# A change to a kernel

A Trainium2 kernel in raw Bass. Each change is traced through the code before it is run; then its result is given, and at the end why.

## The inputs

From the reference program:

~~~python
D_MODEL = 1024
BATCH = 1
SEQ = 256
DEPTH = 2
N_MIXERS = 2
N_RET = (DEPTH + 1) // 2
N_LRU = DEPTH // 2
RET_HEADS = D_MODEL // 256
RET_DK = 256
RET_DV = 2 * RET_DK
RET_QK_W = RET_HEADS * RET_DK
RET_V_W = RET_HEADS * RET_DV
RET_CHUNK = 128
ROPE_BASE = 10000.0
LRU_WIDTH = 1536
LRU_BLOCK = 256
LRU_BLOCKS = LRU_WIDTH // LRU_BLOCK
LRU_CONV = 4
LRU_C = 8.0
D_FF = ((8 * D_MODEL // 3 + 255) // 256) * 256
NORM_EPS = 1e-6
DEPTH_2 = 1
GRID_W = 64
CTX_LEN = 256
D_SSD = D_MODEL
SSD_HEADDIM = 64
SSD_HEADS = D_SSD // SSD_HEADDIM
SSD_GROUPS = 4
SSD_HEADS_PER_GROUP = SSD_HEADS // SSD_GROUPS
SSD_STATE = 128
CONV_W = 5
CHUNK = 128
CONV_DIM = D_SSD + 2 * SSD_GROUPS * SSD_STATE
D_FOURIER = D_MODEL // 2
FOURIER_GROUPS = 4
FOURIER_CH = D_FOURIER // FOURIER_GROUPS
D_MIX = D_SSD + D_FOURIER
D_PROJ = D_SSD + CONV_DIM + 2 * SSD_HEADS + D_FOURIER
N_EXPERT_GROUPS = 4
EXPERTS_PER_GROUP = 8
N_EXPERTS = N_EXPERT_GROUPS * EXPERTS_PER_GROUP
TOP_K_INNER = 2
def setup_inputs(seed=0):
    out = dict(first_inputs(seed))
    for name, value in second_inputs(seed + 1).items():
        if name != "x":
            out[name + "_2"] = value
    return out
def setup_inputs(seed=0):
    import zlib
    import numpy as np
    out = dict(_drawn_inputs(seed))
    spreads = {}
    factors = {'lru_gate_b': 14.461,
     'ctx_2': 4.232,
     'norm1_2': 2.885,
     'conv_b_2': 8.0,
     'd_skip_2': 200.0,
     'ssd_norm_2': 3.546,
     'b_rg_2': 21.957,
     'b_re_2': 18.345,
     'norm2_2': 3.251}
    for name, (base, spread) in spreads.items():
        noise = np.random.default_rng([zlib.crc32(name.encode()), seed]).standard_normal(out[name].shape)
        drawn = base * np.exp(spread * noise) if base else spread * noise
        out[name] = jnp.asarray(drawn.astype(out[name].dtype))
    for name, factor in factors.items():
        out[name] = (out[name] * factor).astype(out[name].dtype)
    return out
~~~

## The kernel

This version passes the check below. Parts that the changes do not touch are left out, as marked.

~~~python
from contextlib import ExitStack
import numpy as np
import concourse.bass as bass
from concourse import mybir
F32 = mybir.dt.float32
I32 = mybir.dt.int32
ALU = mybir.AluOpType
ACT = mybir.ActivationFunctionType
AX_X = mybir.AxisListType.X
P = 128
T = 256
D = 1024
KD = D // P
EPS = 1e-6
HEADS, DK, DV = 4, 256, 512
KV = HEADS * DV // P
LW = 1536
KL = LW // P
LCONV = 4
LPAD = LCONV - 1
FF = 2816
KF = FF // P
SH, SP_, SG_, SN = 16, 64, 4, 128
KX, KB = D // P, SG_ * SN // P
CONV = 5
CPAD = CONV // 2
ND = 2 * SH
FG = 4
NG, NJ, FE = 4, 8, 512
NE = NG * NJ
KE = FE // P
CAP = 64
UNIT = 4096
BPU = UNIT // P
RING = 6
ROT = 6
STAT, MODB = 6, 7
_VEC = [("norm_g", 8 * KD), ("lconv_w", LCONV * KL), ("lconv_b", KL), ("lgate_b", 2 * KL), ("a_param", KL),
# ... lines 39 to 45 left out
NVEC = _n
STREAM = [("mod", 0, 2), ("ret_q", 0, 2), ("ret_k", 0, 2), ("ret_g", 0, 4), ("ret_v", 0, 4), ("ret_out", 0, 4),
# ... lines 48 to 56 left out
DENSE = _n
EXPERT_UNITS = 3 * NE
BODY = 12
TILE, _seq = {}, []
def _tiles(name, n):
    _seq.extend((name, i) for i in range(n))
# ... lines 63 to 78 left out
TURN_LAG = 3
# ... lines 80 to 92 left out
def head_order():
    yield "cb", 0
    yield "row", 0
    yield "row", 1
    for h in range(SH):
        if h + 2 < SH:
            if (h + 2) % 4 == 0:
                yield "cb", (h + 2) // 4
            yield "row", h + 2
        yield "y", h
# ... lines 103 to 113 left out
def two_blocks(nc, a, out):
    ctx = ExitStack()
    with ctx:
        def sb(name, shape, dt=F32):
            return ctx.enter_context(nc.sbuf_tensor(name, shape, dt))
        def sem(name):
            return ctx.enter_context(nc.semaphore(name))
        ps = ctx.enter_context(nc.psum_tensor("ps", [P, 8, 512], F32))
        ring = [sb(f"ring{s}", [P, UNIT]) for s in range(RING)]
        X = sb("X", [P, KD, T])
# ... lines 124 to 139 left out
        HM = sb("HM", [P, 2 * KD, T])
        SQ = sb("SQ", [P, KD, T])
        work = sb("work", [P, 13888])
        H, M = HM[:, 0:KD, :], HM[:, KD:2 * KD, :]
# ... lines 144 to 146 left out
        def cut(v, *dims):
            if len(dims) == 1:
                return v
            if len(dims) == 2:
                return v.rearrange("p (a b) -> p a b", b=dims[1])
            return v.rearrange("p (a b c) -> p a b c", b=dims[1], c=dims[2])
        def at(off, *dims, of=None):
            return cut((work if of is None else of)[:, off:off + int(np.prod(dims))], *dims)
        def col(name, i=0, n=1, rows=P):
            return vec[0:rows, VOFF[name][0] + i:VOFF[name][0] + i + n]
# ... lines 157 to 171 left out
        def r_tiles(i, n=1):
            return M[:, i:i + n, :] if i < KD else lr_tail[:, i - KD:i - KD + n, :]
# ... lines 174 to 202 left out
        rt = at(704, 24, 64)
        S2, SGb, SGt = at(2240, 2, T), at(2752, 2, T), at(3264, 2, T)
        xg = at(3776, KD, P)
        gs, hs, hT = at(4800, FE), at(5312, FE), at(6848, KE, P)
# ... lines 207 to 211 left out
        s = {n: sem(n) for n in (
# ... lines 213 to 217 left out
            "m_ready", "even_head", "y_ready", "exp_arg", "exp_ready", "msk_ready", "route_ready", "moe_init",
            "eq_ready", "sel_ready", "gath_full", "xg_ready", "sc_full", "sc_free", "gu_full", "gs_ready",
            "hs_ready", "ht_full", "ht_ready", "y_full", "yp_ready", "out_done", "dve_step", "act_step")}
        def bank(t):
            return ps[:, t % ROT, :]
        def await_room(pe, t):
            if t >= ROT:
                pe.wait_ge(bank_read[t % ROT], t // ROT)
        def await_full(eng, t):
            eng.wait_ge(bank_full[t % ROT], t // ROT + 1)
        def await_read(eng, t):
            eng.wait_ge(bank_read[t % ROT], t // ROT + 1)
        NORMS = [("h", 0), ("x", 0), ("h", 1), ("x", 1), ("h", 2), ("x", 2), ("h", 3), ("x", 3), ("h", 4), ("h", 5),
                 ("h", 6), ("h", 7), ("h", 8)]
        def await_norm(eng, n):
            kind, i = NORMS[n]
            eng.wait_ge(s["h_ready"] if kind == "h" else s["x_ready"], (KD if kind == "h" else 4) * (i + 1))
# ... lines 235 to 243 left out
            def expert_round(r):
                with sp.Fori(0, EXPERT_UNITS // BODY) as b:
                    for j in range(BODY):
                        u = DENSE + j
                        sp.wait_ge(slot_used[u % RING], b * (BODY // RING) + r * (EXPERT_UNITS // RING) + u // RING)
                        sp.dma_start(ring[u % RING][:, :], a["experts"][bass.ds(b * BODY + j, 1)]
                                     .rearrange("u p n -> (u p) n")).then_inc(slot_full[u % RING], 16)
# ... lines 251 to 275 left out
        def _(pe):
            left = []
            def weights(name, i):
                u = UNIT_AT[name, i]
                pe.wait_ge(slot_full[u % RING], 16 * (u // RING + 1))
                if 0 < u < DENSE - 1:
                    left.append(slot_used[(u - 1) % RING])
                return ring[u % RING]
            def mm(o, l, r, start, stop, inc=None):
                i = pe.matmul(o, l, r, start=start, stop=stop)
                if left:
                    assert inc is None
                    i.then_inc(left.pop(), 1)
                elif inc is not None:
                    i.then_inc(inc, 1)
# ... lines 291 to 304 left out
            def modulation(i):
                w = weights("mod", i)
                if i == 0:
                    pe.wait_ge(s["csil_ready"], 1)
                for m in range(4):
                    for c in range(KD):
                        b = m * KD + c
                        mm(ps[:, MODB, (4 * i + m) * 2:(4 * i + m) * 2 + 2], w[:, b * P:(b + 1) * P], csil[:, c, :],
                           c == 0, c == KD - 1, s["mod_full"] if m == 3 and c == KD - 1 else None)
            def norm_sums(squares):
                for j in range(4):
                    squares(j)
                    for c in (2 * j, 2 * j + 1):
                        mm(ps[:, STAT, 0:T], ones[:, :], SQ[:, c, :], c == 0, c == KD - 1,
                           s["stats_full"] if c == KD - 1 else None)
            def squares_of_input(i):
                return lambda j: pe.wait_ge(s["sq_ready"], 4 * i + j + 1)
            def squares_of_tiles(name):
                return lambda j: await_read(pe, TILE[name, j])
            def h_tiles(i):
                return lambda c: pe.wait_ge(s["h_ready"], KD * i + c + 1)
            def turned(t, srcs, last=True):
                for n, src in enumerate(srcs):
                    i = pe.transpose(bank(t)[:, n * P:(n + 1) * P], src, ident[:, :])
                i.then_inc(bank_full[t % ROT], 1)
# ... lines 330 to 344 left out
            def scores(h):
                t = TILE[f"s{h}", 0]
                await_room(pe, t)
                pe.wait_ge(s["rope_done"], 4 + h + 1)
                for c in range(2):
                    mm(bank(t)[:, 0:T], k[:, 2 * h + c, 0:P], q[:, 2 * h + c, :], c == 0, c == 1)
                for c in range(2):
                    mm(bank(t)[:, T:T + P], k[:, 2 * h + c, P:T], q[:, 2 * h + c, P:T], c == 0, c == 1,
                       bank_full[t % ROT] if c == 1 else None)
            def values(h):
                await_read(pe, TILE[f"s{h}", 0])
                await_read(pe, TILE["v", 2 * h + 1])
                t0, t1 = TILE[f"o{h}", 0], TILE[f"o{h}", 1]
                await_room(pe, t0)
                mm(bank(t0), sT[:, h % 2, 0:P], v[:, 0, h * DV:(h + 1) * DV], True, True, bank_full[t0 % ROT])
                await_room(pe, t1)
                mm(bank(t1), sT[:, h % 2, P:T], v[:, 0, h * DV:(h + 1) * DV], True, False)
                mm(bank(t1), sT[:, h % 2, T:T + P], v[:, 1, h * DV:(h + 1) * DV], False, True, bank_full[t1 % ROT])
            def turn_head(h):
                for tau in range(2):
                    t = TILE[f"t{h}", tau]
                    await_room(pe, t)
                    await_read(pe, TILE[f"o{h}", tau])
                    turned(t, [on[:, (2 * h + tau) % 4, c * P:(c + 1) * P] for c in range(4)])
# ... lines 369 to 380 left out
            def ffn(layer, i):
                gemm(f"ffn_in{layer}", f"ffn_in{layer}", 2 * KF, KD, lambda c: H[:, c, :], h_tiles(i))
                gemm(f"ffn_out{layer}", f"ffn_out{layer}", KD, KF, lambda c: hidden[:, c, :],
                     lambda c: await_read(pe, TILE[f"ffn_in{layer}", c // 2 * 2 + 1]))
# ... lines 385 to 416 left out
            def turn(m):
                pe.wait_ge(s["wt_ready"], m + 1)
                t = TILE["turn", m]
                await_room(pe, t)
                blocks = [wctx[:, m % 2, 0:P], wctx[:, m % 2, P:T]]
                if m < KX:
                    blocks += [xs_lat[:, m, 0:P], xs_lat[:, m, P:T]]
                turned(t, blocks)
# ... lines 425 to 435 left out
                mm(bank(t)[0:ND, :], wdt[:, c, :], hcat[:, c, :], c == 0, c == KD - 1,
                   bank_full[t % ROT] if c == KD - 1 else None)
            for m in range(KB):
                gemm("ssd_c", "ssd_in", 1, KD, lambda c: hcat[:, c, T:2 * T], per=1, first_block=m * KD,
                     first_tile=KX + KB + m)
                if m < TURN_LAG:
                    turn(KX + KB - TURN_LAG + m)
            gemm("ssd_z", "ssd_z", KX, KD, lambda c: hcat[:, c, T:2 * T])
            gemm("ssd_f", "ssd_f", FG, KD, lambda c: hcat[:, c, T:2 * T])
            t = TILE["dt_tok", 0]
            await_room(pe, t)
            pe.wait_ge(s["dt_ready"], 1)
            for n, src in enumerate((a_lat[:, 0:P], a_lat[:, P:T], dtx[:, T:T + P], dtx[:, T + P:2 * T],
                                     dtx[:, 0:P], dtx[:, P:T])):
                i = pe.transpose(bank(t)[:, n * ND:(n + 1) * ND], src, ident[0:ND, 0:ND])
            i.then_inc(bank_full[t % ROT], 1)
            pe.wait_ge(s["xw_ready"], 4)
            await_read(pe, TILE["turn", KX + KB - 1])
            await_read(pe, TILE["turn", KX + KB - 2])
            for g in range(SG_):
                t = TILE["state", g]
                await_room(pe, t)
                for d in range(2):
                    for tau in range(2):
                        mm(bank(t)[:, d * 256:(d + 1) * 256], b_tok[:, tau, g * P:(g + 1) * P],
                           xw[:, 2 * d + tau, g * 256:(g + 1) * 256], tau == 0, tau == 1,
                           bank_full[t % ROT] if d == 1 and tau == 1 else None)
            pe.wait_ge(s["wt_ready"], KX + 2 * KB)
            for kind, i in head_order():
                if kind == "cb":
                    t = TILE["cb", i]
                    await_room(pe, t)
                    for j in range(2):
                        mm(bank(t)[:, j * T:(j + 1) * T], b_lat[:, i, j * P:(j + 1) * P], c_lat[:, i, :], True, True,
                           bank_full[t % ROT] if j == 1 else None)
                elif kind == "row":
                    t = TILE["row", i]
                    await_room(pe, t)
                    for d in range(2):
                        n = d * SH + i
                        mm(bank(t)[:, d * T:(d + 1) * T], ident[0:ND, n:n + 1].to_broadcast([ND, P]), a_lat[:, :], True,
                           True, bank_full[t % ROT] if d == 1 else None)
                else:
                    t = TILE["y", i // 2]
                    if i % 2 == 0:
                        await_room(pe, t)
                    if i == 0:
                        await_read(pe, TILE["state", 2])
                        await_read(pe, TILE["state", 3])
                    pe.wait_ge(s["m_ready"], i + 1)
                    rows = slice((i % 2) * SP_, (i % 2 + 1) * SP_)
                    xh = [xs_tok[:, 2 + j, i * SP_:(i + 1) * SP_] for j in range(2)]
                    dm, par = decm[:, i % 2], i % 2
                    state_of = h0[:, i // 4, :]
                    lo = (i % 4) * SP_
                    mm(bank(t)[rows, 0:T], xh[0], dm[:, 0, 0:T], True, False)
                    mm(bank(t)[rows, 0:P], xh[0], dm[:, 0, T:T + P], False, False)
                    mm(bank(t)[rows, P:T], xh[1], dm[:, 1, 0:P], False, False)
                    mm(bank(t)[rows, 0:T], xh[1], dm[:, 1, P:P + T], False, False)
                    mm(bank(t)[rows, 0:T], state_of[:, lo:lo + SP_], ce[:, par, 0:T], False, False)
                    mm(bank(t)[rows, 0:T], state_of[:, 256 + lo:256 + lo + SP_], ce[:, par, T:2 * T], False, True,
                       bank_full[t % ROT] if i % 2 == 1 else s["even_head"])
            def fourier(g):
                t = TILE["dft", 3 * g]
                await_room(pe, t)
                if g == 0:
                    await_read(pe, TILE["ssd_f", 1])
                    pe.wait_ge(s["ld_wfour"], 16)
                for tau in range(2):
                    mm(bank(t)[:, tau * 256:(tau + 1) * 256], mix[:, KX + g, tau * P:(tau + 1) * P], ccs, True, True,
                       bank_full[t % ROT] if tau == 1 else None)
                await_room(pe, t + 1)
                await_read(pe, t)
                for n, (tau, part, tab) in enumerate(((0, 0, clx), (1, 0, clx), (0, 1, slx), (1, 1, slx))):
                    lo = tau * 256 + part * P
                    mm(bank(t + 1)[:, 0:T], zz[:, g % 2, lo:lo + P], tab[:, tau, :], n == 0, n == 3,
                       bank_full[(t + 1) % ROT] if n == 3 else None)
                await_room(pe, t + 2)
                await_read(pe, t + 1)
                mm(bank(t + 2)[:, 0:T], wfour[:, g, :], spec[:, g % 2, :], True, True, bank_full[(t + 2) % ROT])
            fourier(0)
            norm_sums(squares_of_input(6))
            for g in range(1, FG):
                fourier(g)
            gemm("mix_out", "mix_out", KD, KX + FG, lambda c: mix[:, c, :],
                 lambda c: pe.wait_ge(s["h_ready"], KD * 6 + c + 1) if c < KX else await_read(pe, TILE["dft", 3 * (c - KX) + 2]))
            norm_sums(squares_of_input(7))
            pe.wait_ge(s["ld_route"], 16)
            pe.wait_ge(s["h_ready"], KD * 8)
            t = TILE["route", 0]
            for tau in range(2):
                for half in range(2):
                    tt = TILE["t_tok", 2 * tau + half]
                    await_room(pe, tt)
                    turned(tt, [H[:, 4 * half + c, tau * P:(tau + 1) * P] for c in range(4)])
            await_room(pe, t)
            for tau in range(2):
                for c in range(KD):
                    mm(bank(t)[:, tau * 64:tau * 64 + NG + NE], H[:, c, tau * P:(tau + 1) * P], wroute[:, c, :],
                       c == 0, c == KD - 1, bank_full[t % ROT] if tau == 1 and c == KD - 1 else None)
            t = TILE["route", 1]
            await_room(pe, t)
            pe.wait_ge(s["msk_ready"], 1)
            mm(bank(t)[:, 0:NE], upper[:, :], msk[:, 0, :], True, True)
            mm(bank(t)[:, NE:2 * NE], ones[:, :], msk[:, 0, :], True, False)
            mm(bank(t)[:, NE:2 * NE], upper[:, :], msk[:, 1, :], False, True)
            mm(bank(t)[:, 2 * NE:3 * NE], ones[:, :], msk[:, 0, :], True, False)
            mm(bank(t)[:, 2 * NE:3 * NE], ones[:, :], msk[:, 1, :], False, True, bank_full[t % ROT])
            for j in range(4):
                await_read(pe, TILE["t_tok", j])
            pe.wait_ge(s["route_ready"], 1)
            pe.wait_ge(s["moe_init"], 1)
            n_rounds = pe.value_load(rounds[0:1, 0:1], min_val=1, max_val=T // CAP)
            def scatter(use0, n0, par):
                for part in range(4):
                    pe.wait_ge(s["sc_free"], use0 + (n0 + part + 1))
                    for m in range(2):
                        c = 2 * part + m
                        i = pe.matmul(ps[:, 6 + (n0 + part) % 2, m * T:(m + 1) * T], yp[:, c * P:(c + 1) * P],
                                      SGt[:, par, :], start=True, stop=True)
                    i.then_inc(s["sc_full"], 1)
            def gather(par, count):
                pe.wait_ge(s["sel_ready"], count)
                for c in range(KD):
                    for tau in range(2):
                        i = pe.matmul(ps[:, 2 + c // 4, (c % 4) * P:(c % 4 + 1) * P],
                                      t_tok[:, tau, c * P:(c + 1) * P], S2[:, par, tau * P:(tau + 1) * P],
                                      start=tau == 0, stop=tau == 1)
                i.then_inc(s["gath_full"], 1)
            gather(0, 1)
            with pe.Fori(0, n_rounds) as r:
                with pe.Fori(0, EXPERT_UNITS // BODY) as b:
                    turns = r * (EXPERT_UNITS // BODY) + b
                    for par in range(2):
                        pair = turns * 2 + par
                        def expert_weights(j):
                            u = DENSE + 6 * par + j
                            pe.wait_ge(slot_full[u % RING], turns * (16 * BODY // RING) + 16 * (u // RING + 1))
                            left.append(slot_used[(u - 2) % RING])
                            return ring[u % RING]
                        pe.wait_ge(s["xg_ready"], pair * 2 + 2)
                        for up in range(2):
                            w = expert_weights(2 * up), expert_weights(2 * up + 1)
                            for c in range(KD):
                                for e in range(2):
                                    mm(ps[e * CAP:(e + 1) * CAP, up, :], xg[:, c, e * CAP:(e + 1) * CAP],
                                       w[e][:, c * FE:(c + 1) * FE], c == 0, c == KD - 1,
                                       s["gu_full"] if e == 1 and c == KD - 1 else None)
                        pe.wait_ge(s["sc_free"], turns * 10 + (5 * par + 1))
                        for tau in range(2):
                            i = pe.transpose(ps[:, 6 + 5 * par % 2, tau * P:(tau + 1) * P],
                                             SGb[:, par, tau * P:(tau + 1) * P], ident[:, :])
                        i.then_inc(s["sc_full"], 1)
                        gather(1 - par, pair + 2)
                        pe.wait_ge(s["hs_ready"], pair + 1)
                        for c in range(KE):
                            i = pe.transpose(ps[:, 0, c * P:(c + 1) * P], hs[:, c * P:(c + 1) * P], ident[:, :])
                        i.then_inc(s["ht_full"], 1)
                        pe.wait_ge(s["yp_ready"], pair + 1)
                        scatter(turns * 10, 5 * par + 1, 1 - par)
                        pe.wait_ge(s["ht_ready"], pair + 1)
                        w = expert_weights(4), expert_weights(5)
                        for c in range(KE):
                            for half in range(2):
                                for e in range(2):
                                    lo = c * D + half * 512
                                    mm(ps[e * CAP:(e + 1) * CAP, 4 + half, :], hT[:, c, e * CAP:(e + 1) * CAP],
                                       w[e][:, lo:lo + 512], c == 0, c == KE - 1,
                                       s["y_full"] if e == 1 and c == KE - 1 and half == 1 else None)
            pe.wait_ge(s["yp_ready"], n_rounds * (NE // 2) + 1)
            scatter(n_rounds * (5 * NE // 2), 0, 1)
            norm_sums(squares_of_input(8))
        @block.scalar
        def _(act):
            steps = [0]
            def fn(o, i, f, inc=None, **kw):
                x = act.activation(o, i, f, **kw)
                if inc is not None:
                    x.then_inc(inc, 1)
                return x
            def settle(x):
                x.then_inc(s["act_step"], 1)
                steps[0] += 1
                act.wait_ge(s["act_step"], steps[0])
            def read(t, o, f=ACT.Copy, cols=512, **kw):
                await_full(act, t)
                fn(o, bank(t)[:, 0:cols], f, bank_read[t % ROT], **kw)
            def pairs(v, j):
                return v[:, 2 * j:2 * j + 2, :].rearrange("p a b -> p (a b)")
            def squares(src, ready):
                for j in range(4):
                    ready(j)
                    fn(pairs(SQ, j), pairs(src, j), ACT.Square, s["sq_ready"])
            def inv_rms(n):
                act.wait_ge(s["stats_full"], n + 1)
                if n:
                    await_norm(act, n - 1)
                settle(fn(lnb[:, :], ps[:, STAT, 0:T], ACT.Ln, scale=1.0 / D, bias=col("eps")))
                fn(rstd[:, :], lnb[:, :], ACT.Exp, s["rstd_ready"], scale=-0.5)
            def mixer_out(name):
                for j in range(4):
                    t = TILE[name, j]
                    await_full(act, t)
                    fn(pairs(M, j), bank(t), ACT.Copy)
                    fn(pairs(SQ, j), bank(t), ACT.Square, bank_read[t % ROT])
            def x_after(i):
                return lambda j: act.wait_ge(s["x_ready"], 4 * i + j + 1)
            act.wait_ge(s["ld_vec"], 16)
            fn(csil[:, :, :].rearrange("p a b -> p (a b)"), col("c", 0, 2 * KD), ACT.Silu, s["csil_ready"])
            act.wait_ge(s["ld_x"], 16)
            squares(X, lambda j: None)
            inv_rms(0)
            act.wait_ge(s["lsp_dve"], 1)
            fn(lsp[:, 0, :], lsp[:, 0, :], ACT.Exp, s["lsp_act"], scale=-1.0)
            act.wait_ge(s["lsp_dve"], 2)
            fn(lsp[:, 2, :], lsp[:, 1, :], ACT.Ln, s["lsp_act"])
            for j in range(8):
                read(TILE["g", j], pairs(sg, j), ACT.Silu)
            for j in range(8):
                h, tau = divmod(j, 2)
                read(TILE["v", j], v[:, tau, h * DV:(h + 1) * DV])
            for j in range(2 * HEADS):
                act.wait_ge(s["omv_ready"], j + 1)
                settle(fn(oln[:, j:j + 1], omv[:, j, 1:2], ACT.Ln, bias=col("eps")))
                fn(ors[:, j:j + 1], oln[:, j:j + 1], ACT.Exp, s["ors_ready"], scale=-0.5)
            mixer_out("ret_out")
            inv_rms(1)
            squares(X, x_after(0))
            inv_rms(2)
            def ffn(layer):
                for j in range(KF // 2):
                    tg, tu = TILE[f"ffn_in{layer}", 2 * j], TILE[f"ffn_in{layer}", 2 * j + 1]
                    if j >= 2:
                        await_read(act, tu - 4)
                    read(tg, act2[:, j % 2, :], ACT.Silu)
                mixer_out(f"ffn_out{layer}")
            ffn(0)
            inv_rms(3)
            squares(X, x_after(1))
            inv_rms(4)
            act.wait_ge(s["pads_zero"], 1)
            for j in range(KL // 2):
                t = TILE["lru_u", j]
                await_full(act, t)
                fn(upad[:, 2 * j:2 * j + 2, LPAD:], cut(bank(t), 2, T), ACT.Copy, bank_read[t % ROT])
            for j in range(KL // 2):
                read(TILE["lru_y", j], pairs(gy, j), ACT.Gelu_apprx_tanh)
            for n in range(KL // 2):
                for gate in range(2):
                    t = TILE["lru_gate", 2 * n + gate]
                    await_full(act, t)
                    for m in range(2):
                        i = 2 * n + m
                        o = (r_tiles(i) if gate == 0 else li[:, i:i + 1, :]).rearrange("p a b -> p (a b)")
                        fn(o, bank(t)[:, m * T:(m + 1) * T], ACT.Sigmoid, bank_read[t % ROT] if m == 1 else None,
                           bias=col("lgate_b", gate * KL + i))
            act.wait_ge(s["lsp_dve"], 3)
            for n in range(3):
                for i in range(4 * n, 4 * n + 4):
                    if i == 0:
                        await_read(act, TILE["lru_gate", KL - 1])
                        await_read(act, TILE["lru_gate", KL - 2])
                    fn(la[:, i, :], r_tiles(i)[:, 0, :], ACT.Exp, s["a_ready"] if i % 4 == 3 else None,
                       scale=nsp8[:, i:i + 1])
            for n in range(3):
                act.wait_ge(s["a_ready"], n + 1)
                for i in range(4 * n, 4 * n + 4):
                    fn(r_tiles(i)[:, 0, :], r_tiles(i)[:, 0, :], ACT.Tanh, s["th_ready"] if i % 4 == 3 else None,
                       scale=sp8[:, i:i + 1])
            for n in range(3):
                act.wait_ge(s["lsq_arg"], n + 1)
                u4 = uc[:, 4 * n:4 * n + 4, :].rearrange("p a b -> p (a b)")
                fn(u4, u4, ACT.Sqrt, s["lsq_ready"])
            mixer_out("lru_out")
            inv_rms(5)
# ... lines 711 to 720 left out
            def padded(m):
                t = TILE["ssd_in", m]
                await_full(act, t)
                if m >= 3:
                    act.wait_ge(s["conv_ready"], m - 2)
                if m < KX + KB:
                    fn(pad3[:, m % 3, :, CPAD:CPAD + T], cut(bank(t), 2, T), ACT.Copy, bank_read[t % ROT])
                else:
                    fn(pad3[:, m % 3, 1, CPAD:CPAD + T], bank(t)[:, 0:T], ACT.Copy, bank_read[t % ROT])
            def silu_tile(m):
                act.wait_ge(s["conv_ready"], m + 1)
                o = xs_lat[:, m, :] if m < KX else b_lat[:, m - KX, :] if m < KX + KB else c_lat[:, m - KX - KB, :]
                if m < KX + KB:
                    fn(wctx[:, m % 2, :], conv2[:, m % 2, 0, :], ACT.Silu)
                fn(o, conv2[:, m % 2, 1, :], ACT.Silu, s["wt_ready"])
            def turned_tile(m):
                t = TILE["turn", m]
                await_full(act, t)
                if m < KX:
                    fn(xs_tok[:, :, m * P:(m + 1) * P], cut(bank(t), 4, P), ACT.Copy, bank_read[t % ROT])
                else:
                    g = m - KX
                    fn(b_tok[:, :, g * P:(g + 1) * P], cut(bank(t)[:, 0:T], 2, P), ACT.Copy, bank_read[t % ROT])
# ... lines 744 to 788 left out
            def fourier(g):
                t = TILE["dft", 3 * g]
                read(t, zz[:, g % 2, :])
                read(t + 1, spec[:, g % 2, :], cols=T)
                read(t + 2, mix[:, KX + g, :], cols=T)
# ... lines 794 to 808 left out
            def gathered(count):
                act.wait_ge(s["gath_full"], count)
                for half in range(2):
                    fn(xg[:, 4 * half:4 * half + 4, :].rearrange("p a b -> p (a b)"), ps[:, 2 + half, :], ACT.Copy,
                       s["xg_ready"])
            gathered(1)
            with act.Fori(0, n_rounds) as r:
                with act.Fori(0, EXPERT_UNITS // BODY) as b:
                    for par in range(2):
                        pair = r * (NE // 2) + b * 2 + par
                        act.wait_ge(s["gu_full"], pair * 2 + 1)
                        fn(gs, ps[:, 0, :], ACT.Silu, s["gs_ready"])
                        act.wait_ge(s["ht_full"], pair + 1)
                        fn(hT[:, :, :].rearrange("p a b -> p (a b)"), ps[:, 0, :], ACT.Copy, s["ht_ready"])
                        gathered(pair + 2)
                        act.wait_ge(s["y_full"], pair + 1)
                        fn(yp, ps[:, 4:6, :].rearrange("p a b -> p (a b)"), ACT.Copy, s["yp_ready"])
            squares(X, x_after(4))
            inv_rms(12)
        @block.vector
        def _(dve):
            steps = [0]
            def settle(x):
                x.then_inc(s["dve_step"], 1)
                steps[0] += 1
                dve.wait_ge(s["dve_step"], steps[0])
            def tt(o, x, y, op, inc=None):
                i = dve.tensor_tensor(out=o, in0=x, in1=y, op=op)
                if inc is not None:
                    i.then_inc(inc, 1)
                return i
            def ts(o, x, s1, op0, s2=None, op1=None, inc=None):
                i = dve.tensor_scalar(o, x, s1, s2, op0, op1) if op1 is not None else dve.tensor_scalar(o, x, s1, None, op0)
                if inc is not None:
                    i.then_inc(inc, 1)
                return i
            def stt(o, x, sc, y, op0, op1, inc=None):
                i = dve.scalar_tensor_tensor(out=o, in0=x, scalar=sc, in1=y, op0=op0, op1=op1)
                if inc is not None:
                    i.then_inc(inc, 1)
                return i
            MUL, ADD, SUB, MAX, EQ = ALU.mult, ALU.add, ALU.subtract, ALU.max, ALU.is_equal
            def log1p_end(e, w, l, x, o):
                settle(ts(w, w, 1.0, SUB))
                settle(stt(o, w, 0.0, w, EQ, ADD))
                settle(dve.reciprocal(o, o))
                settle(tt(o, o, e, MUL))
                settle(tt(o, o, l, MUL))
                settle(stt(w, w, 0.0, e, EQ, MUL))
                settle(tt(o, o, w, ADD))
                settle(stt(o, x, 0.0, o, MAX, ADD))
            def normed(n, src, dst, gain, shift=None):
                dve.wait_ge(s["rstd_ready"], n + 1)
                for c in range(KD):
                    if shift is None:
                        stt(dst(c), src(c), gain(c), rstd[:, :], MUL, MUL, s["h_ready"])
                    else:
                        settle(stt(dst(c), src(c), gain(c), rstd[:, :], MUL, MUL))
                        ts(dst(c), dst(c), shift(c), ADD, inc=s["h_ready"])
            def add_normed(n, gain):
                dve.wait_ge(s["rstd_ready"], n + 1)
                for j in range(4):
                    for c in (2 * j, 2 * j + 1):
                        i = stt(M[:, c, :], M[:, c, :], gain(c), rstd[:, :], MUL, MUL)
                    settle(i)
                    x2 = X[:, 2 * j:2 * j + 2, :]
                    tt(x2, x2, M[:, 2 * j:2 * j + 2, :], ADD, s["x_ready"])
            def gain_of(i):
                return lambda c: col("norm_g", i * KD + c)
# ... lines 878 to 902 left out
            def decayed(h):
                t = TILE[f"s{h}", 0]
                await_full(dve, t)
                tt(sT[:, h % 2, :], bank(t)[:, 0:384], decay[:, h, :], MUL, bank_read[t % ROT])
# ... lines 907 to 916 left out
            def gated(h):
                for tau in range(2):
                    t = TILE[f"t{h}", tau]
                    await_full(dve, t)
                    if h == 0:
                        for j in range(8):
                            await_read(dve, TILE["g", j])
                    g4 = sg[:, 4 * h:4 * h + 4, tau * P:(tau + 1) * P]
                    tt(g4, g4, cut(bank(t), 4, P), MUL, bank_read[t % ROT])
# ... lines 926 to 930 left out
            def ffn(layer):
                for j in range(KF // 2):
                    tg, tu = TILE[f"ffn_in{layer}", 2 * j], TILE[f"ffn_in{layer}", 2 * j + 1]
                    await_read(dve, tg)
                    await_full(dve, tu)
                    tt(hidden[:, 2 * j:2 * j + 2, :], cut(act2[:, j % 2, :], 2, T), cut(bank(tu), 2, T), MUL,
                       bank_read[tu % ROT])
# ... lines 938 to 951 left out
            def four(v, n):
                return v[:, 4 * n:4 * n + 4, :]
# ... lines 954 to 978 left out
            bm = col("b_mod", 0, 6 * KD).unsqueeze(2).to_broadcast([P, 6 * KD, 2])
            settle(tt(mod[:, :, :], ps[:, MODB, 0:12 * KD].rearrange("p (a b) -> p a b", b=2), bm, ADD))
            for n, (chunk, which, gain) in enumerate(((1, 1, "norm1"), (1, 0, "norm1"), (4, 0, "norm2"))):
                i = stt(coef[:, n, :], mod[:, chunk * KD:(chunk + 1) * KD, which], 1.0, col(gain, 0, KD), ADD, MUL)
# ... lines 983 to 1042 left out
            for d in range(2):
                for tau in range(2):
                    w16 = tok6[:, 4 + tau, d * SH:(d + 1) * SH].unsqueeze(2).to_broadcast([P, SH, SP_])
                    tt(cut(xw[:, 2 * d + tau, :], SH, SP_), cut(xs_tok[:, tau, :], SH, SP_), w16, MUL, s["xw_ready"])
            def y_out(pair):
                t = TILE["y", pair]
                await_full(dve, t)
                yx = xs_lat[:, pair, :]
                stt(yx, yx, col("d_skip", pair), bank(t)[:, 0:T], MUL, ADD, bank_read[t % ROT])
                await_read(dve, t)
                if pair == 0:
                    for j in range(4):
                        await_read(dve, TILE["ssd_z", j])
                tt(yx, yx, mix[:, pair, :], MUL, s["y_ready"])
            dve.wait_ge(s["ld_ssd"], 16)
            await_full(dve, TILE["state", SG_ - 1])
# ... lines 1059 to 1084 left out
                for j in range(2):
                    mid = T - j * P
                    stt(dm[:, j, 0:mid], dm[:, j, 0:mid], tok6[:, 2 + j, h:h + 1], cbx[:, j, 0:mid], MUL, MUL)
                    stt(dm[:, j, mid:384], dm[:, j, mid:384], tok6[:, 2 + j, SH + h:SH + h + 1], cbx[:, j, mid:384], MUL,
                        MUL, s["m_ready"] if j == 1 else None)
                if h % 2 == 0 and h >= 2:
                    y_out(h // 2 - 1)
            y_out(KX - 1)
            normed(10, lambda c: xs_lat[:, c, :], lambda c: mix[:, c, :], lambda c: col("ssd_norm", c))
            for j in range(4):
                t = TILE["mix_out", j]
                await_full(dve, t)
                for m in range(2):
                    c = 2 * j + m
                    stt(X[:, c, :], bank(t)[:, m * T:(m + 1) * T], mod[:, 2 * KD + c, 0:1], X[:, c, :], MUL, ADD,
                        bank_read[t % ROT] if m == 1 else None)
            normed(11, lambda c: X[:, c, :], lambda c: H[:, c, :], lambda c: coef[:, 2, c:c + 1],
                   lambda c: mod[:, 3 * KD + c, 0:1])
            dve.memset(macc[:, :, :], 0.0)
            dve.memset(yp, 0.0).then_inc(s["yp_ready"], 1)
            dve.memset(SGt[:, 0, :], 0.0).then_inc(s["sc_free"], 1)
            dve.memset(SGt[:, 1, :], 0.0).then_inc(s["sc_free"], 1)
            t = TILE["route", 0]
            await_full(dve, t)
            bias = col("b_route", 0, NG + NE).unsqueeze(1).to_broadcast([P, 2, NG + NE])
            tt(logits[:, :, :], cut(bank(t)[:, 0:128], 2, 64)[:, :, 0:NG + NE], bias, ADD, bank_read[t % ROT])
            await_read(dve, t)
            def wide(x, n):
                return x.unsqueeze(2).to_broadcast([P, 2, n])
            def reduce(o, x, op):
                return dve.tensor_reduce(o, x, AX_X, op)
            def first_max(o, x, top, tmp, n):
                settle(reduce(top, x, MAX))
                settle(tt(o, x, wide(top, n), EQ))
                settle(tt(o, o, col("desc", NJ - n, n).unsqueeze(1).to_broadcast([P, 2, n]), MUL))
                settle(reduce(tmp, o, MAX))
                settle(tt(o, o, wide(tmp, n), EQ))
            def r2(i):
                return rt[:, i, 0:2]
            def r2n(i, n):
                return cut(rt[:, i, 0:2 * n], 2, n)
            lg = logits[:, :, 0:NG]
            top, tmp, og = r2(2), r2(3), r2n(4, NG)
            first_max(og, lg, top, tmp, NG)
            tt(r2n(0, NG), lg, wide(top, NG), SUB, s["exp_arg"])
            pick = rt[:, 16, 0:64].rearrange("p (t j g) -> p t j g", t=2, g=NG)
            le = logits[:, :, NG:NG + NE].rearrange("p t (g j) -> p t j g", g=NG)
            for tau in range(2):
                i = tt(pick[:, tau], le[:, tau], og[:, tau:tau + 1, :].to_broadcast([P, NJ, NG]), MUL)
            settle(i)
            ls, o1, o2, ls2 = r2n(5, NJ), r2n(6, NJ), r2n(7, NJ), r2n(8, NJ)
            for tau in range(2):
                i = reduce(ls[:, tau, :], pick[:, tau], ADD)
            settle(i)
            first_max(o1, ls, r2(9), tmp, NJ)
            settle(stt(ls2, o1, -3.0e38, ls, MUL, ADD))
            first_max(o2, ls2, r2(10), tmp, NJ)
            tt(r2(13), r2(10), r2(9), SUB, s["exp_arg"])
            settle(tt(r2n(11, NJ), o1, o2, ADD))
            for tau in range(2):
                i = tt(cut(msk[:, tau, :], NG, NJ), og[:, tau, :].unsqueeze(2).to_broadcast([P, NG, NJ]),
                       r2n(11, NJ)[:, tau:tau + 1, :].to_broadcast([P, NG, NJ]), MUL,
                       s["msk_ready"] if tau == 1 else None)
            dve.wait_ge(s["exp_ready"], 2)
            settle(reduce(r2(12), r2n(1, NG), ADD))
            settle(ts(r2(15), r2(14), 1.0, ADD))
            settle(tt(r2(12), r2(12), r2(15), MUL))
            settle(dve.reciprocal(r2(17), r2(12)))
            settle(tt(r2(18), r2(17), r2(14), MUL))
            settle(tt(r2n(19, NJ), o1, wide(r2(17), NJ), MUL))
            settle(tt(r2n(20, NJ), o2, wide(r2(18), NJ), MUL))
            settle(tt(r2n(21, NJ), r2n(19, NJ), r2n(20, NJ), ADD))
            for tau in range(2):
                i = tt(cut(gw[:, tau, :], NG, NJ), og[:, tau, :].unsqueeze(2).to_broadcast([P, NG, NJ]),
                       r2n(21, NJ)[:, tau:tau + 1, :].to_broadcast([P, NG, NJ]), MUL)
            settle(i)
            t = TILE["route", 1]
            await_full(dve, t)
            dve.wait_ge(s["msk_ready"], 1)
            settle(stt(pos1[:, :, :], cut(bank(t)[:, 0:2 * NE], 2, NE), 1.0, msk[:, :, :], ADD, MUL))
            pP = posP[:, 0:NE // 2, :].rearrange("p a (t e) -> p t a e", t=2)
            gP = gateP[:, 0:NE // 2, :].rearrange("p a (t e) -> p t a e", t=2)
            for tau in range(2):
                ts(pP[:, tau], cut(pos1[:, tau, :], NE // 2, 2), 1.0, SUB)
                i = ts(gP[:, tau], cut(gw[:, tau, :], NE // 2, 2), 1.0, MUL)
            settle(i)
            ts(posP[:, NE // 2, :], posP[:, 0, :], float(CAP), SUB)
            settle(dve.tensor_copy(gateP[:, NE // 2, :], gateP[:, 0, :]))
            settle(reduce(rt[:, 22, 0:1], bank(t)[:, 2 * NE:3 * NE], MAX))
            settle(ts(rt[:, 22, 1:2], rt[:, 22, 0:1], float(CAP), ALU.is_gt, 1.0, ADD))
            for n in range(2, T // CAP):
                settle(stt(rt[:, 22, 1:2], rt[:, 22, 0:1], float(CAP * n), rt[:, 22, 1:2], ALU.is_gt, ADD))
            dve.tensor_copy(rounds[:, 0:1], rt[:, 22, 1:2]).then_inc(s["route_ready"], 1)
            dve.wait_ge(s["route_ready"], 1)
            ts(rt[:, 23, 0:1], rt[:, 22, 0:1], 1.0, MUL, inc=s["moe_init"])
            n_rounds = dve.value_load(rounds[0:1, 0:1], min_val=1, max_val=T // CAP)
            iota4 = iota[:, :].unsqueeze(1).to_broadcast([P, 4, CAP])
            def scatter_add(use0, n0):
                for part in range(4):
                    dve.wait_ge(s["sc_full"], use0 + (n0 + part + 1))
                    m2 = macc[:, 2 * part:2 * part + 2, :]
                    tt(m2, m2, cut(ps[:, 6 + (n0 + part) % 2, :], 2, T), ADD, s["sc_free"])
            def select(lo, par, count):
                pc = posP.rearrange("p a b -> p (a b)")[:, bass.ds(lo, 4)].unsqueeze(2).to_broadcast([P, 4, CAP])
                gc = gateP.rearrange("p a b -> p (a b)")[:, bass.ds(lo, 4)].unsqueeze(2).to_broadcast([P, 4, CAP])
                tt(cut(S2[:, par, :], 4, CAP), iota4, pc, EQ, s["eq_ready"])
                dve.wait_ge(s["eq_ready"], count)
                tt(cut(SGb[:, par, :], 4, CAP), cut(S2[:, par, :], 4, CAP), gc, MUL, s["sel_ready"])
            select(0, 0, 1)
            with dve.Fori(0, n_rounds) as r:
                with dve.Fori(0, EXPERT_UNITS // BODY) as b:
                    turns = r * (EXPERT_UNITS // BODY) + b
                    for par in range(2):
                        pair = turns * 2 + par
                        select(b * 8 + 4 * par + 4, 1 - par, pair + 2)
                        dve.wait_ge(s["gs_ready"], pair + 1)
                        dve.wait_ge(s["gu_full"], pair * 2 + 2)
                        tt(hs, gs, ps[:, 1, :], MUL, s["hs_ready"])
                        dve.wait_ge(s["sc_full"], turns * 10 + (5 * par + 1))
                        dve.tensor_copy(SGt[:, par, :], ps[:, 6 + 5 * par % 2, 0:T]).then_inc(s["sc_free"], 1)
                        scatter_add(turns * 10, 5 * par + 1)
                dve.wait_ge(s["sel_ready"], (r + 1) * (NE // 2) + 1)
                ts(posP.rearrange("p a b -> p (a b)"), posP.rearrange("p a b -> p (a b)"), float(CAP), SUB,
                   inc=s["moe_init"])
                dve.wait_ge(s["moe_init"], r + 2)
            scatter_add(n_rounds * (5 * NE // 2), 0)
            dve.wait_ge(s["sc_free"], n_rounds * (5 * NE // 2) + 6)
            for c in range(KD):
                stt(X[:, c, :], macc[:, c, :], mod[:, 5 * KD + c, 0:1], X[:, c, :], MUL, ADD,
                    s["x_ready"] if c % 2 == 1 else None)
            normed(12, lambda c: X[:, c, :], lambda c: H[:, c, :], lambda c: col("final", c))
def _units(x):
    n = -(-x.shape[1] // UNIT)
    if n * UNIT != x.shape[1]:
        x = np.concatenate([x, np.zeros((P, n * UNIT - x.shape[1]), x.dtype)], 1)
    return x.reshape(P, n, UNIT).transpose(1, 0, 2)
def _blocks(w, tiles=None):
    kt, mt = w.shape[0] // P, w.shape[1] // P
    x = w.reshape(kt, P, mt, P).transpose(1, 2, 0, 3)
    if tiles is not None:
        x = x[:, tiles]
    return _units(x.reshape(P, -1))
def _rows(w):
    return w.reshape(-1, P, w.shape[1]).transpose(1, 0, 2)
def _cols(x):
    return np.moveaxis(x.reshape(*x.shape[:-1], -1, P), -1, 0).reshape(P, -1)
def _constants():
    f = np.float32
    tok = np.arange(T)
    inv = (f(1.0) / (f(10000.0) ** (np.arange(DK // 2, dtype=f) / f(DK // 2)))).astype(f)
    ang = (tok.astype(f)[None, :] * inv[:, None]).astype(f).astype(np.float64)
    ret = np.zeros((P, 2560), f)
    ret[:, 0:512] = np.tile(np.cos(ang), 2)
    ret[:, 512:1024] = np.tile(np.sin(ang), 2)
    key, query = np.arange(P)[:, None], np.concatenate([tok, np.arange(P)])[None, :]
    for h in range(HEADS):
        lg = np.log1p(-np.exp2(-5.0 - h))
        rel = (query - key).astype(np.float64)
        ret[:, 1024 + 384 * h:1408 + 384 * h] = np.where(rel >= 0, np.exp(np.maximum(rel, 0) * lg), 0) * DK ** -0.5
    ssd = np.zeros((P, 2048), f)
    ch = 2 * np.pi * (np.outer(np.arange(P), np.arange(P)) % P) / P
    ssd[:, 0:P], ssd[:, P:256] = np.cos(ch), np.sin(ch)
    ln = 2 * np.pi * (np.outer(tok, tok) % T) / T
    norm = (T * P) ** -0.5
    for tau in range(2):
        ssd[:, 256 + T * tau:256 + T * (tau + 1)] = np.cos(ln[tau * P:(tau + 1) * P]) * norm
        ssd[:, 768 + T * tau:768 + T * (tau + 1)] = -np.sin(ln[tau * P:(tau + 1) * P]) * norm
    off = f(-1.0e30)
    for j in range(2):
        kk = np.arange(P)[:, None] + j * P
        fw, bw = (tok[None, :] if j == 0 else tok[None, P:]), (tok[None, :P] if j == 0 else tok[None, :])
        ssd[:, 1280 + 384 * j:1664 + 384 * j] = np.concatenate(
            [np.where(fw >= kk, f(0), off), np.where(bw <= kk, f(0), off)], 1)
    glob = np.concatenate([np.tile(np.arange(CAP, dtype=f), (P, 1)), np.eye(P, dtype=f),
                           np.triu(np.ones((P, P), f), 1)], 1)
    return ret, ssd, glob
def _layout(i):
    one = {n: np.asarray(x) for n, x in i.items()}
    wr = one["ret_w_in"][0]
    lo = 2 * HEADS * DK
    hv = HEADS * DV
    ffn_order = [t for j in range(KF // 2) for t in (2 * j, 2 * j + 1, KF + 2 * j, KF + 2 * j + 1)]
    gate = one["lru_gate_w"][0]
    gate_units = []
    for u in range(2):
        x = gate[:, 3 * u:3 * u + 3].reshape(2, 3, 2, P, 2, P)
        gate_units.append(_units(x.transpose(3, 1, 0, 4, 2, 5).reshape(P, -1)))
    wi = one["w_in_2"][0]
    z0, x0 = 0, D
    b0 = x0 + D
    c0 = b0 + SG_ * SN
    t0 = c0 + SG_ * SN
    f0 = t0 + ND
    parts = {
        "mod": _blocks(one["w_mod_2"][0]),
        "ret_q": _blocks(wr[:, 0:D]), "ret_k": _blocks(wr[:, D:lo]), "ret_g": _blocks(wr[:, lo + hv:]),
        "ret_v": np.concatenate([_units(_rows(wr[:, lo + h * DV:lo + (h + 1) * DV]).reshape(P, -1)) for h in range(HEADS)]),
        "ret_out": _blocks(one["ret_w_out"][0]),
        "lru_y": _blocks(one["lru_w_in"][0][:, 0:LW]), "lru_u": _blocks(one["lru_w_in"][0][:, LW:]),
        "lru_gate": np.concatenate(gate_units), "lru_out": _blocks(one["lru_w_out"][0]),
        "ssd_xs": _blocks(wi[:, x0:b0]), "ssd_b": _blocks(wi[:, b0:c0]), "ssd_c": _blocks(wi[:, c0:t0]),
        "ssd_z": _blocks(wi[:, z0:x0]), "ssd_f": _blocks(wi[:, f0:]), "mix_out": _blocks(one["w_out_2"][0]),
    }
    for layer in range(2):
        parts[f"ffn_in{layer}"] = _blocks(one["ffn_w_in"][layer], ffn_order)
        parts[f"ffn_out{layer}"] = _blocks(one["ffn_w_out"][layer])
    dense = np.concatenate([parts[name][first:first + n] for name, first, n in STREAM])
    experts = []
    for e in range(0, NE, 2):
        for name in ("w_eg_2", "w_eu_2", "w_ed_2"):
            experts += [_units(_rows(one[name][0, x]).reshape(P, -1)) for x in (e, e + 1)]
    vec = np.zeros((P, NVEC), np.float32)
    def put(name, x, rows=P):
        off, n = VOFF[name]
        vec[0:rows, off:off + n] = x
    put("norm_g", _cols(one["norm_g"]))
    put("lconv_w", _cols(one["lru_conv_w"][0]))
    put("lconv_b", _cols(one["lru_conv_b"][0]))
    put("lgate_b", _cols(one["lru_gate_b"][0].reshape(2, LW)))
    put("a_param", _cols(one["lru_a_param"][0]))
    put("b_mod", _cols(one["b_mod_2"][0]))
    put("norm1", _cols(one["norm1_2"][0]))
    put("conv_w", _cols(one["conv_w_2"][0]))
    put("conv_b", _cols(one["conv_b_2"][0]))
    put("d_skip", _cols(np.repeat(one["d_skip_2"][0], SP_)))
    put("ssd_norm", _cols(one["ssd_norm_2"][0]))
    put("norm2", _cols(one["norm2_2"][0]))
    put("final", _cols(one["final_norm_2"]))
    put("c", np.stack([_cols(one["c_2"][0]), _cols(one["c_ctx_2"])], 2).reshape(P, -1))
    put("b_route", np.broadcast_to(np.concatenate([one["b_rg_2"][0], one["b_re_2"][0].reshape(-1)]), (P, NG + NE)))
    put("dt_bias", one["dt_bias_2"][0].reshape(ND, 1), ND)
    put("a_log", one["a_log_2"][0].reshape(ND, 1), ND)
    put("eps", np.float32(EPS))
    put("desc", np.arange(NJ, 0, -1, dtype=np.float32))
    put("forward", np.ones((SH, 1), np.float32), SH)
    put("backward", (np.arange(ND) >= SH).astype(np.float32)[:, None], ND)
# ... lines 1321 to 1327 left out
def kernel(**inputs):
    from concourse import bacc
    from concourse.bass_utils import run_bass_kernel_spmd
    nc = bacc.Bacc("TRN2", target_bir_lowering=False, num_devices=1)
    arrays = {f"in_{n}": np.ascontiguousarray(x) for n, x in _layout(inputs).items()}
    dram = {n[3:]: nc.dram_tensor(n, x.shape, F32, kind="ExternalInput").ap() for n, x in arrays.items()}
    out = nc.dram_tensor("out", (P, KD, T), F32, kind="ExternalOutput").ap()
    two_blocks(nc, dram, out)
    y = run_bass_kernel_spmd(nc, [arrays], core_ids=[0]).results[0]["out"]
    return np.ascontiguousarray(y.transpose(2, 1, 0)).reshape(1, T, D)
~~~

## The check

Each version is built for the chip and then run in the instruction-level simulator with its race detector on. The run must end, and the outputs must be finite and agree with the reference within bounds. A version can fail by a data race, a semaphore race, a deadlock, NaN or inf, wrong values, a read of memory that it has not written, or a refusal by the build. The simulator fills memory that was never written with NaN and refuses most reads of bytes that still belong to an earlier tile.

## Change 1, to the kernel above

~~~diff
--- before.py
+++ after.py
@@ -575,15 +575,18 @@
                             return ring[u % RING]
                         pe.wait_ge(s["xg_ready"], pair * 2 + 2)
                         for up in range(2):
+                            if up:
+                                pe.wait_ge(s["yp_ready"], pair + 1)
+                                scatter(turns * 10, 5 * par, 1 - par)
                             w = expert_weights(2 * up), expert_weights(2 * up + 1)
                             for c in range(KD):
                                 for e in range(2):
                                     mm(ps[e * CAP:(e + 1) * CAP, up, :], xg[:, c, e * CAP:(e + 1) * CAP],
                                        w[e][:, c * FE:(c + 1) * FE], c == 0, c == KD - 1,
                                        s["gu_full"] if e == 1 and c == KD - 1 else None)
-                        pe.wait_ge(s["sc_free"], turns * 10 + (5 * par + 1))
+                        pe.wait_ge(s["sc_free"], turns * 10 + (5 * par + 5))
                         for tau in range(2):
-                            i = pe.transpose(ps[:, 6 + 5 * par % 2, tau * P:(tau + 1) * P],
+                            i = pe.transpose(ps[:, 6 + (5 * par + 4) % 2, tau * P:(tau + 1) * P],
                                              SGb[:, par, tau * P:(tau + 1) * P], ident[:, :])
                         i.then_inc(s["sc_full"], 1)
                         gather(1 - par, pair + 2)
@@ -591,8 +594,6 @@
                         for c in range(KE):
                             i = pe.transpose(ps[:, 0, c * P:(c + 1) * P], hs[:, c * P:(c + 1) * P], ident[:, :])
                         i.then_inc(s["ht_full"], 1)
-                        pe.wait_ge(s["yp_ready"], pair + 1)
-                        scatter(turns * 10, 5 * par + 1, 1 - par)
                         pe.wait_ge(s["ht_ready"], pair + 1)
                         w = expert_weights(4), expert_weights(5)
                         for c in range(KE):
@@ -1197,12 +1198,12 @@
                     for par in range(2):
                         pair = turns * 2 + par
                         select(b * 8 + 4 * par + 4, 1 - par, pair + 2)
+                        scatter_add(turns * 10, 5 * par)
                         dve.wait_ge(s["gs_ready"], pair + 1)
                         dve.wait_ge(s["gu_full"], pair * 2 + 2)
                         tt(hs, gs, ps[:, 1, :], MUL, s["hs_ready"])
-                        dve.wait_ge(s["sc_full"], turns * 10 + (5 * par + 1))
-                        dve.tensor_copy(SGt[:, par, :], ps[:, 6 + 5 * par % 2, 0:T]).then_inc(s["sc_free"], 1)
-                        scatter_add(turns * 10, 5 * par + 1)
+                        dve.wait_ge(s["sc_full"], turns * 10 + (5 * par + 5))
+                        dve.tensor_copy(SGt[:, par, :], ps[:, 6 + (5 * par + 4) % 2, 0:T]).then_inc(s["sc_free"], 1)
                 dve.wait_ge(s["sel_ready"], (r + 1) * (NE // 2) + 1)
                 ts(posP.rearrange("p a b -> p (a b)"), posP.rearrange("p a b -> p (a b)"), float(CAP), SUB,
                    inc=s["moe_init"])
~~~

### Trace

1. The diff, in order.
 - PE, `up` loop: at `up` = 1 a `yp_ready` wait and `scatter(turns * 10, 5 * par, 1 - par)` come in. They use PSUM banks 6/7, `sc_free`, `sc_full`, `yp` and `SGt[:, 1 - par]`.
 - PE transpose of `SGb[:, par]`: its wait moves from `5*par+1` to `5*par+5`, and its bank from `6 + 5*par%2` to `6 + (5*par+4)%2`.
 - PE, after `ht_full`: the old `yp_ready` wait and `scatter(..., 5*par+1, ...)` go away.
 - DVE: `scatter_add` moves to just after `select`, with `n0` = `5*par`. The `SGt` copy becomes the last item of the pair, waiting for `sc_full` at `5*par+5`.

2. Numbering of the bank 6/7 uses. A turn still has ten uses. Pair `par` 0 has scatter uses 0, 1, 2, 3 and transpose use 4; `par` 1 has scatter uses 5 to 8 and transpose use 9. Banks alternate by use parity: 6, 7, 6, 7, 6 and then 7, 6, 7, 6, 7. The DVE reads `6 + (n0 + part) % 2` and `6 + (5 * par + 4) % 2`, the same banks. Ten is even, so every turn repeats this.

3. Is a bank overwritten before it is drained? The two `SGt` memsets raise `sc_free` to 2, and each drained use adds 1. Use N waits for N+1, which means uses 0 to N-2 are drained. Use N-2 is the previous user of that bank. Transpose use 4 waits for 5, so uses 0 to 2 are drained. PSUM reuse closes, for the middle trips too.

4. Do the waits deadlock? Take pair 0. The DVE selects for pair 1, then waits for `sc_full` at 1. The PE has `gather(0, 1)` satisfied, ACT fills `xg`, and the gate matmuls run. `yp_ready` is 1 from the memset, the scatter runs with `sc_free` at 2, and the DVE drains each part. The up matmuls, transpose use 4, and `gather(1, 2)` follow; `sel_ready` is already 2. ACT produces `gs` from the gate half alone, so `hs` proceeds. In pair 1, `yp_ready` at 2 comes from ACT after `y_full` of pair 0, which the PE has already issued. No cycle appears.

5. The `left` list: at `up` = 0, `expert_weights` is called twice and the first two `mm` calls pop both entries. At `up` = 1 the scatter comes before its weights and uses `pe.matmul` directly, so it pops nothing. The assertion on `inc` is only approached at c = 0, where `inc` is None.

6. Who writes `SGt[:, 1 - par]` before the moved scatter reads it? The writer is the DVE copy of the preceding pair, `dve.tensor_copy(SGt[:, par, :], ...).then_inc(s["sc_free"], 1)`. In the old numbering a copy drained use M and the next scatter began at use M+6, waiting for `sc_free` M+7, so uses through M+4, the copy included, were done. In the new numbering the copy drains use M and the next scatter begins at use M+1.

7. With numbers: pair 0's copy drains use 4. After uses 0 to 3, `sc_free` is 2 + 4 = 6; the copy makes it 7. Pair 1's scatter part 0 is use 5 and waits `use0 + (n0 + part + 1)` = 0 + 5 + 0 + 1 = 6. That value is reached before the copy. Part 1 waits for 7 and is covered; part 0 is not. Part 0 issues two matmuls with `SGt[:, 0, :]` as the moving operand.

8. Does some other wait of the PE order the copy before use 5?
 - `xg_ready` at `pair*2+2` = 4 comes from ACT after `gath_full` 2. That gather waited for `sel_ready` 2, from the `select` at the head of DVE pair 0, before the copy.
 - `yp_ready` at 2 follows `y_full` 1, which follows `ht_ready` 1, then `ht_full` 1, then `hs_ready` 1. The DVE issues `tt(hs, ...)` before the copy, so `hs_ready` does not carry it.
 - `slot_full` comes from the SP loads, whose waits are on `slot_used`, raised by the PE.
 - `sel_ready` 3, whose `select` follows the copy on the DVE, is awaited only by `gather(1 - par, pair + 2)` after pair 1's scatter.
 No wait carries the copy. The Trainium skill's architecture overview says engines run in parallel and synchronise only through semaphores, and that unsynchronised access to one memory is a hazard.

9. Is the gap limited to one trip? Pair 2 (turn 1, par 0): the copy of pair 1 drains use 9 and makes `sc_free` 12, while use 10 waits for 11. The same gap of one. The closing `scatter(n_rounds * (5 * NE // 2), 0, 1)` has, with one round, use 80 waiting for 81, while the copy of use 79 makes 82. Every pair after the first, and the tail, has it.

10. The first pair: part 0 waits for `sc_free` 1, while the second memset, of `SGt[:, 1]`, raises it to 2. Here the PE has earlier waited for `route_ready` and `moe_init`, from DVE instructions well after the memsets, with `settle` waits and the skill's strict FIFO queue between. This trip closes.

11. Remaining buffers.
 - `SGt[:, par]` overwritten by the copy: its last readers, the scatter of the pair before, precede the transpose in PE order, and matmuls complete in order by the Trainium skill's TensorE page. The copy waits for that transpose's `sc_full`.
 - `SGb[:, 1 - par]` rewritten by `select`: the preceding copy waited for the transpose that read it.
 - `yp` rewritten by ACT: this follows `y_full`, later on the PE than the scatter.
 - The final `sc_free` wait of `n_rounds*80 + 6` equals 2 + 80 per round + 4.
 These close.

12. Forecast: counts, banks and progress hold, but in each pair after the first, part 0 of the scatter reads the `SGt` half written by the preceding copy with a threshold one too low. In time the copy probably lands well ahead, since the down projection and the gate matmuls lie between, so values would likely stay right. The access is unordered all the same, and a data race report on `SGt` between DVE write and PE read is expected first. The remaining doubt is whether the detector credits a semaphore value already past the threshold.

Verdict before the run: it fails with a data race (chance of passing: 13 in 100).

### Result

The version failed with a data race.

~~~text
RaceCondition: Single-core race (core 0)
READ(work) without proper synchronization with prior op WRITE(work) which is DVE instruction #649, but this READ is only synchronized with DVE instructions through #648.
Prior Instruction I-6341 : DVE TensorCopy wait:S[sc_full]>=R[DVE_tmp_6338] out=[dt.float32@work_set+3264:[[13888, 128], [1, 256]]] in=[dt.float32@ps_set+3072:[[4096, 128], [1, 256]]]  update:S[sc_free]++1
Current Instruction I-4186 :  PE Matmult wait:S[sc_free]>=R[PE_tmp_4183] out=[dt.float32@ps_set+3584:[[4096, 128], [1, 256]]] in=[dt.float32@work_set+3264:[[13888, 128], [1, 256]], dt.float32@work_set+5824:[[13888, 128], [1, 128]]] start_tensor_calc=True stop_tensor_calc=True tile_size=(128, 128) tile_position=(0, 0) 
~~~

## Trying a fix

Step 7 found it. `work_set+3264` is `SGt[:, 0, :]`; DVE #649 is use 4's copy from bank 6 (`ps_set+3072`), and I-4186 is use 5's first matmul into bank 7 (`ps_set+3584`), covered only through #648. Mending `scatter` also covers the tail from step 9.

~~~diff
--- before.py
+++ after.py
@@ -549,5 +549,5 @@
             def scatter(use0, n0, par):
                 for part in range(4):
-                    pe.wait_ge(s["sc_free"], use0 + (n0 + part + 1))
+                    pe.wait_ge(s["sc_free"], use0 + (n0 + max(part + 1, 2)))
                     for m in range(2):
                         c = 2 * part + m
~~~

Part 0 now waits for 7 at use 5 and 82 at the one-round tail, so the preceding copy is counted. Pair 0 waits for 2, already supplied by the memsets. The copy needs only its own transpose, issued before the next scatter, so no cycle arises. Parts 1 to 3 keep their thresholds, and no increment changes. The remaining risk is a second fault hidden by the first; the other buffers appear ordered. Chance of passing: 92 in 100.

The patched version passed the check.

The pass confirms that part 0 of `scatter` now follows the `SGt` copy; the patched version was not run on a chip. The patch cures the fault: 7 at use 5 and, after one round, 82 at use 80 are the copies' own values. It gives up only part 0's start before that copy. "The copy needs only its own transpose" is too narrow: in DVE order it also follows the `sc_full` waits of `scatter_add` and the `gs_ready` and `gu_full` waits. The PE raises `sc_full` and `gu_full` before the next scatter, and ACT raises `gs_ready` from the gate half that the PE finished earlier, so there is still no cycle.

## Why change 1 failed

The deciding rule is in the code: `sc_free` starts at 2 from two memsets and each drained use adds 1, so a wait for N+1 at use N proves uses 0 to N-2 drained and says nothing of use N-1. Before the change a pair's copy was its first use, and between it and its reader lay four scatter uses and, except at the tail, the next transpose, so the ring's threshold covered it.

The copy closely follows `hs`, while the PE still has the transposes, down projection and gate matmuls, so a stale read on a chip is unlikely but nothing forbids it; not run.

The trace in hindsight. The forecast was right, by the real cause. Step 7 decided it, and step 8 ruled out every other wait; both hold, as do the counts of steps 6 and 9. The doubt of step 12 is settled: the detector did not credit a value that the counter would probably already have passed. The report names pair 1's instance; the later pairs and the tail share the arithmetic, and the patched version raises their threshold too. No second fault was named.

To carry over. When uses of a shared counter are renumbered so that a buffer's writer becomes the use just before its reader, recompute the reader's first threshold against the writer's own increment, unless another wait already orders the two: a wait sized for reusing a two-bank ring proves only the uses up to the one two back.
